# A change to a kernel

A Trainium2 kernel in Tile. Each change is traced through the code before it is run; then its result is given, and at the end why.

## The inputs

From the reference program:

~~~python
D_MODEL = 1024
BATCH = 1
SEQ = 512
DEPTH = 1
SSD_EXPAND = 2
SSD_D_INNER = SSD_EXPAND * D_MODEL
SSD_HEAD_DIM = 64
SSD_N_HEADS = SSD_D_INNER // SSD_HEAD_DIM
SSD_N_GROUPS = 4
SSD_D_STATE = 128
SSD_CONV = 4
SSD_CHUNK = 128
SSD_CONV_DIM = SSD_D_INNER + 2 * SSD_N_GROUPS * SSD_D_STATE
ATT_HEAD_DIM = 64
ATT_N_HEADS = D_MODEL // ATT_HEAD_DIM
ATT_N_KV = 4
ATT_WINDOW = 128
ATT_BLOCK = 128
ATT_SCALE = ATT_HEAD_DIM ** -0.5
ROPE_THETA = 500000.0
ROPE_DIM = ATT_HEAD_DIM // 4
MOE_N_GROUPS = 8
MOE_EXPERTS_PER_GROUP = 8
MOE_N_EXPERTS = MOE_N_GROUPS * MOE_EXPERTS_PER_GROUP
MOE_TOP_K = 2
MOE_D_FF = 256
MOE_BLOCK = 128
RMS_EPS = 1e-6
COL_Z = SSD_D_INNER
COL_XBC = SSD_CONV_DIM
COL_DT = SSD_N_HEADS
COL_Q = ATT_N_HEADS * ATT_HEAD_DIM
COL_K = ATT_N_KV * ATT_HEAD_DIM
COL_V = ATT_N_KV * ATT_HEAD_DIM
COL_GATE = D_MODEL
IN_COLS = COL_Z + COL_XBC + COL_DT + COL_Q + COL_K + COL_V + 2 * COL_GATE
DEPTH_2 = 2
N_META = 16
BLOCK_Q = 128
SB_HEADS = 16
EPS = 1e-6
def setup_inputs(seed=0):
    out = dict(first_inputs(seed))
    for name, value in second_inputs(seed + 1).items():
        if name != "x":
            out[name + "_2"] = value
    return out
def setup_inputs(seed=0):
    import zlib
    import numpy as np
    out = dict(_drawn_inputs(seed))
    spreads = {}
    factors = {'ssd_norm_g': 2.845,
     'q_norm_g': 8.0,
     'k_norm_g': 7.701,
     'sinks': 64.0,
     'b_router_group': 4.063,
     'b_router_expert': 4.328,
     'kv_norm_g_2': 2.823,
     'kv_k_norm_g_2': 6.59,
     'b_norm_g_2': 5.737,
     'b_q_norm_g_2': 5.703,
     'b_subln_g_2': 3.027}
    for name, (base, spread) in spreads.items():
        noise = np.random.default_rng([zlib.crc32(name.encode()), seed]).standard_normal(out[name].shape)
        drawn = base * np.exp(spread * noise) if base else spread * noise
        out[name] = __import__('jax').numpy.asarray(drawn.astype(out[name].dtype))
    for name, factor in factors.items():
        out[name] = (out[name] * factor).astype(out[name].dtype)
    return out
~~~

## The kernel

This version passes the check below. Parts that the changes do not touch are left out, as marked.

~~~python
# ... lines 1 to 5 stand in the diff
from concourse import mybir
F32 = mybir.dt.float32
F32R = mybir.dt.float32r
BF16 = mybir.dt.bfloat16
I32 = mybir.dt.int32
AF = mybir.ActivationFunctionType
ALU = mybir.AluOpType
AX = mybir.AxisListType
ET = mybir.EngineType
PSUM = bass.MemoryType.PSUM
DRAM = bass.MemoryType.DRAM
D = 1024
T1 = 512
T2 = 528
# ... lines 20 to 49 left out
class K:
    def __init__(self, ctx, tc, I, O):
        self.ctx, self.tc, self.nc, self.I, self.O = ctx, tc, tc.nc, I, O
        self.evac_n = 0
        self.mw, self.morder = {}, [(0, 0), (0, 1), (0, 2), (1, 0), (1, 1), (2, 0), (2, 1), (3, 0), (3, 1), (1, 2), (2, 2)] + [
            x for e in range(4, 64) for x in ((e, 0), (e, 1), (e - 1, 2))] + [(63, 2)]
        self.setup()
    def setup(self):
        tc, ctx, nc = self.tc, self.ctx, self.nc
        self.cp = ctx.enter_context(tc.tile_pool(name="cst", bufs=1))
        self.st = ctx.enter_context(tc.tile_pool(name="st", bufs=1))
        self.gp = ctx.enter_context(tc.tile_pool(name="gp", bufs=1))
        self.ps = ctx.enter_context(tc.tile_pool(name="ps", bufs=1, space=PSUM))
        self.dr = ctx.enter_context(tc.tile_pool(name="dr", bufs=1, space=DRAM))
# ... lines 64 to 71 left out
        self.xs = ExitStack()
        self.xp = self.xs.enter_context(tc.tile_pool(name="xp", bufs=1, side="right"))
# ... lines 74 to 77 left out
    NRAW, NSPL = 3, 2
    mn = 0
    def S(self, dt=F32, name="s"):
        return self.act.tile([128, self.slot], dt, tag="s", bufs=self.NS, name=name)
    def P(self, tag="m", bufs=6, name="pm"):
        return self.ps.tile([128, 512], F32, tag=tag, bufs=bufs, name=name)
    def pin(self, ins):
        return self.tc.keep_in_program_order(ins)
    @property
    def PV(self):
        k = self
        class Pinned:
            def __getattr__(self, name):
                f = getattr(k.nc.vector, name)
                return lambda *a, **kw: k.pin(f(*a, **kw))
# ... lines 93 to 99 left out
    def load(self, src, w):
        nc = self.nc
        raw = self.st.tile([128, 2112], F32, tag="raw", bufs=self.NRAW, name="raw")
        nc.sync.dma_start(raw[:, :w], src)
        return raw
    def load_split(self, src, w, K=8, raw=None, g=None):
        nc = self.nc
        raw = self.load(src, w) if raw is None else raw
        if g is not None:
            for x in (slice(0, K // 2), slice(K // 2, K)):
                r3 = raw[:, :w].rearrange("p (k c) -> p k c", k=K)[:, x]
                nc.gpsimd.tensor_tensor(r3, r3, g[:, x].unsqueeze(2).to_broadcast([128, K // 2, w // K]), op=ALU.mult)
        h = self.st.tile([128, 2112], F32R, tag="wh", bufs=self.NSPL, name="wh")
        l = self.st.tile([128, 2112], F32R, tag="wl", bufs=self.NSPL, name="wl")
        for x in (slice(0, w // 2), slice(w // 2, w)):
# ... lines 115 to 120 stand in the diff
        self.split_to(h[:, :w], l[:, :w], src, scale)
        return h, l
    def split_to(self, h, l, src, scale=None):
        nc = self.nc
        if scale is None:
            nc.scalar.activation(h, src, AF.Copy)
            nc.vector.tensor_tensor(l, src, h.bitcast(F32), op=ALU.subtract)
        else:
            nc.scalar.activation(h, src, AF.Copy, scale=scale)
            nc.vector.scalar_tensor_tensor(l, src, scale, h.bitcast(F32), op0=ALU.mult, op1=ALU.subtract)
    def mm3(self, out, ah, al, bh, bl, K=8, start=True, stop=True):
        for _ in self.mm3s(out, ah, al, bh, bl, K, K, start, stop):
            pass
    def mm3s(self, out, ah, al, bh, bl, K, step, start=True, stop=True):
        n = 3 * K
        i = 0
        for k in range(K):
            for a, b in ((ah, bh), (ah, bl), (al, bh)):
                self.mm(out, lhsT=a(k), rhs=b(k), start=start and i == 0, stop=stop and i == n - 1)
# ... lines 140 to 150 stand in the diff
            self.nc.vector.tensor_copy(out, in_)
        else:
            self.nc.scalar.activation(out, in_, AF.Copy)
    def rsqrt(self, out, ss, scale, n, name="rs", rows=128):
        nc = self.nc
        v = self.sm.tile([128, 80], F32, tag="rsv", bufs=2, name=name + "v")[0:rows, :n]
        y = self.sm.tile([128, 80], F32, tag="rsy", bufs=2, name=name + "y")[0:rows, :n]
        t = self.sm.tile([128, 80], F32, tag="rst", bufs=2, name=name + "t")[0:rows, :n]
        nc.vector.tensor_scalar(v, ss, scale, EPS, op0=ALU.mult, op1=ALU.add)
        nc.scalar.activation(y, v, AF.Ln)
        nc.scalar.activation(y, y, AF.Exp, scale=-0.5)
# ... lines 162 to 164 left out
    def bc_row(self, src, w, name):
        t = self.cp.tile([128, w], F32, name=name)
        self.nc.gpsimd.dma_start(t, bass.AP(tensor=src.tensor, offset=src.offset, ap=[[0, 128], [1, w]]))
        return t
    def small(self, src, shape, name, dt=F32):
        t = self.cp.tile(shape, dt, name=name)
        self.nc.sync.dma_start(t, src)
        return t
    def weave(self, main, fills, per_step):
        due = 0.0
        for w in main:
            due = min(due, 4.0) + (per_step if per_step is not None else w)
            while due > 0 and fills:
                c = next(fills[0], None)
                if c is None:
                    fills.pop(0)
                else:
                    due -= c
    def rest(self, fills):
        for f in fills:
            for _ in f:
                pass
# ... lines 187 to 190 left out
    def block1_body(self):
        nc, tc, I = self.nc, self.tc, self.I
# ... lines 193 to 195 left out
        for t in range(4):
            xt.append([self.S(name="xa")[:, :512] for _ in range(2)])
# ... lines 198 to 200 left out
        raw0 = [self.load(I["w_xbc"][0], 2048)]
# ... lines 202 to 218 left out
        for k in range(8):
            hh.append(self.X("hh"))
            hl.append(self.X("hl"))
            self.split_to(hh[k], hl[k], ph[k], g1[:, k:k + 1])
# ... lines 223 to 233 left out
        for name, shape in (("xbc_d", [24, 128, 512]), ("bk_d", [4, 128, 512]), ("z_d", [16, 128, 512]),
                            ("gate_d", [2, 512, 1024]), ("oT_d", [8, 128, 512])):
            setattr(self, name, self.dr.tile(shape, F32, name=name))
        self.wide = 2
        self.rest([self.dense_x(conv, 0, 4, raw0)])
        cs = self.sincos(posi)
        dq = [[self.S(name="dq") for _ in range(3)] for _ in range(4)]
        dtr = sm.tile([128, 4, 32], F32, name="dtr")
        for u in range(6):
            w = 264 if u < 4 else 256
            src = I["w_dq264"][u] if u < 4 else I["w_dq256"][u - 4]
            wh, wl = self.load_split(src, 8 * w)
            for t in range(4):
                p = self.PD()
                ts = slice(t * 128, (t + 1) * 128)
                self.mm3(p[:, :w], lambda k: hh[k][:, ts], lambda k: hl[k][:, ts], lambda k: wh[:, k], lambda k: wl[:, k])
                self.evac(dq[t][u // 2][:, (u % 2) * 256:(u % 2 + 1) * 256], p[:, :256])
# ... lines 251 to 255 left out
        fills = [self.dense_x(conv, 4, 12), self.dense_z(0, 4)]
        self.weave(self.swa(dq, qkg, snk, cs), fills, None)
        self.rest(fills)
        acc = [[None] * 2 for _ in range(4)]
        ya = [[None] * 2 for _ in range(4)]
        del hh, hl
        fills = [self.dense_z(4, 8), self.dense_g()]
        self.wide = 1
        self.weave(self.ssd(dskT, sgT, acc, ya, fills), fills, None)
        self.wide = 2
        self.rest(fills)
        x2 = [[self.S(name="x2") for _ in range(2)] for _ in range(4)]
        th = [[self.S(name="th")[:, :512] for _ in range(2)] for _ in range(4)]
# ... lines 269 to 274 left out
        N = self.norm2_prep()
# ... lines 276 to 285 left out
        step = 0
        for _ in self.ssd_out(3, self.last_norm, acc):
# ... lines 288 to 296 left out
        for n in range(4):
            wh, wl = self.load_split(I["w_out"][n], 2048)
# ... lines 299 to 322 left out
    def norm2_prep(self):
        nc, sm, I = self.nc, self.sm, self.I
        self.x2_d = self.dr.tile([512, 1024], F32, name="x2_d")
        nc.gpsimd.tensor_copy(self.ltb, self.c[:, C_LT:C_LT + 128])
        N = dict(g2=[self.S(name="g2")[:, :512] for _ in range(2)], h2={})
        for i in range(2):
            src = I["norm2_g"]
# ... lines 330 to 372 left out
        hT = []
# ... lines 374 to 406 left out
    def router(self):
        nc, pool, rt, CAP = self.nc, self.mt, self.rt, self.CAP
        lg = self.lg
        V = nc.vector
        T = lambda shape, name, dt=F32: rt.tile(shape, dt, name=name)
        K = lambda shape, name, dt=F32: pool.tile(shape, dt, name=name)
# ... lines 413 to 421 left out
        V.tensor_reduce(el, el4, axis=AX.X, op=ALU.add)
        v1, oh1, f1 = self.first_max(el, 8, "a")
        el2 = T([128, 4, 8], "el2")
        V.scalar_tensor_tensor(el2, oh1, NEG, el, op0=ALU.mult, op1=ALU.add)
        v2, oh2, f2 = self.first_max(el2, 8, "b")
        oh = T([128, 4, 8], "oh12")
        V.tensor_tensor(oh, oh1, oh2, op=ALU.add)
# ... lines 429 to 462 left out
        V.tensor_scalar(slot, rank, float(CAP), 8192.0, op0=ALU.is_ge, op1=ALU.mult)
        V.tensor_tensor(eid, eid, rank, op=ALU.add)
        V.tensor_tensor(slot, slot, eid, op=ALU.add)
# ... lines 466 to 469 left out
        V = self.PV
# ... lines 471 to 474 left out
        V.tensor_tensor(sta, cum, cnt, op=ALU.subtract)
# ... lines 476 to 482 left out
        V.tensor_reduce(pg, e, axis=AX.X, op=ALU.add)
        V.reciprocal(pg, pg)
        V.tensor_scalar(s, e2, 1.0, None, op0=ALU.add)
        V.reciprocal(s, s)
        gw = self.gw = [K([128, 4], "gw0"), K([128, 4], "gw1")]
        V.tensor_tensor(gw[0], s, pg, op=ALU.mult)
        V.tensor_tensor(gw[1], gw[0], e2, op=ALU.mult)
        ab = []
        for k in range(2):
            for t in range(4):
                A, B = [rt.tile([128, n], F32, tag="A" + x, bufs=8, name="A" + x) for x, n in (("a", CAP), ("b", 64))]
# ... lines 494 to 507 left out
        V.tensor_tensor(pos, pos, rank, op=ALU.add)
    def moe(self):
        nc, tc, I, CAP = self.nc, self.tc, self.I, self.CAP
        V = nc.vector
        pool = tc.tile_pool
        with pool(name="mt", bufs=1) as self.mt, pool(name="mr", bufs=1) as self.mr, pool(name="mp", bufs=1) as self.mp, ExitStack() as ys:
# ... lines 514 to 537 left out
            W = self.W0
            old = None
            xg = self.xgs[0]
            for e in range(64):
                g, i = divmod(e, GE)
                A = (xg[:, :, i], W)
# ... lines 544 to 550 left out
                if e < 63:
                    W = self.expert_w(e + 1)
# ... lines 553 to 598 left out
        V = self.PV
# ... lines 600 to 604 left out
        V = nc.vector
# ... lines 606 to 617 left out
    def combine_begin(self, hT):
        nc, I = self.nc, self.I
        V = nc.vector
        with self.tc.tile_pool(name="x2p", bufs=1, side="right") as xp:
            prow = self.mp.tile([128, 4, 256], F32R, tag="perm", bufs=2, name="prow").rearrange("p a b -> p (a b)").bitcast(F32)
            for k in range(2):
                pr = self.P()
                for t in range(4):
                    A = xp.tile([128, 128], F32, tag="dg", bufs=2, name="dg")
# ... lines 627 to 658 left out
    def combine(self, hT, PT):
        nc = self.nc
        V = nc.vector
        with self.tc.tile_pool(name="cb", bufs=1, side="right") as cb:
# ... lines 663 to 683 left out
    def overflow(self):
        nc, tc, I, CAP = self.nc, self.tc, self.I, self.CAP
        NB, NM = 1024 // CAP + 1, 511 // CAP + 1
        V = nc.vector
        pa, tab, ph, pq, py, po = [self.P() for _ in range(6)]
        w = self.mp.tile([128, 4, 256], F32R, tag="perm", bufs=2, name="ow").rearrange("p a b -> p (a b)").bitcast(F32)
        hid = self.mp.tile([CAP, 256], F32, tag="sg", bufs=2, name="ohid")
        hT = self.mp.tile([128, 2 * CAP], F32, tag="hT", bufs=2, name="ohT")
        xt = self.mp.tile([128, 512], F32, tag="lo", bufs=2, name="oxt")[:, :8 * CAP]
        idx = self.c[:, C_IOTA:C_IOTA + 64]
        with tc.If(self.full > CAP):
            with tc.tile_pool(name="ov", bufs=1) as ov:
# ... lines 696 to 722 left out
                for k in range(2):
# ... lines 724 to 734 left out
                    for t in range(4):
                        A = ov.tile([128, CAP], F32, tag="oA", bufs=2, name="oA")
# ... lines 737 to 745 left out
                with tc.For_i(0, n, 1) as i:
# ... lines 747 to 754 left out
                    for k, (bp, pp) in enumerate(places):
                        V.tensor_scalar(inb[k], bp, ci, None, op0=ALU.is_equal)
                        for t in range(4):
                            A = perm[t] if k == 0 else ov.tile([128, CAP], F32, tag="oA", bufs=2, name="oA")
# ... lines 759 to 789 left out
        for _ in range(n):
# ... lines 791 to 800 left out
        return pool.tile([128, 2112], F32, tag="raw", bufs=b, name="mraw")[:, :2048]
    def moe_raw(self, e, j):
        while (e, j) not in self.mw:
            self.moe_load(1)
        return self.mw.pop((e, j))
    def expert_w(self, e):
        nc = self.nc
        first = e == 0
        W = []
        for i in range(2):
            raw = self.moe_raw(e, i)
            h, l = [self.st.tile([128, 2112], F32R, tag=x, bufs=self.NSPL, name="m" + x)[:, :2048] for x in ("wh", "wl")]
            for k, c in enumerate((slice(0, 1024), slice(1024, 2048))):
# ... lines 814 to 816 left out
                eng = nc.gpsimd if first or i and (k if e == 1 else e > 2 and not k) else self.PV if e == 2 else nc.vector
# ... lines 818 to 820 left out
    def expert_m(self, A, p, i):
        xc, W = A
# ... lines 823 to 827 left out
        V = nc.vector
# ... lines 829 to 840 left out
        hT = self.mp.tile([128, 2 * CAP], F32, tag="hT", bufs=2, name="hT")
# ... lines 842 to 851 left out
        py = self.P()
# ... lines 853 to 967 left out
        self.oT = {}
# ... lines 969 to 982 left out
    def swa_scores(self, dq, qT, kT, kv, n, mask, snk):
        nc, sm = self.nc, self.sm
        k0 = 0 if n else 128
        nk = 256 - k0
        ks = slice((n - 1) * 128 + k0, (n + 1) * 128)
        qs = slice(n * 128, (n + 1) * 128)
# ... lines 989 to 1009 left out
        nm = sm.tile([128, 4], F32, tag="nm", bufs=3, name="nm")
# ... lines 1011 to 1037 left out
    def swa_values(self, dq, kv, n, w):
        nc = self.nc
        qs = slice(n * 128, (n + 1) * 128)
# ... lines 1041 to 1053 left out
    def dense_x(self, conv, u0, u1, raws=()):
# ... lines 1055 to 1064 left out
        for u in range(u0, u1):
            wh, wl = self.load_split(self.I["w_xbc"][u], 2048, raw=raws.pop(0) if raws else None)
# ... lines 1067 to 1076 left out
    def dense_z(self, u0, u1):
        nc = self.nc
        z_d = self.z_d
        for u in range(u0, u1):
            wh, wl = self.load_split(self.I["w_z"][u], 2048)
            for i in range(2):
                p = self.PD()
                cs = slice(i * 128, (i + 1) * 128)
# ... lines 1085 to 1090 left out
    def dense_g(self):
        nc = self.nc
        gate_d = self.gate_d
        for which in range(2):
            for n in range(4):
                wh, wl = self.load_split(self.I["w_gate_in"][4 * which + n], 2048)
# ... lines 1097 to 1105 left out
    def attn_out(self, ya):
# ... lines 1107 to 1119 left out
        for n in range(4):
            wh, wl = self.load_split(self.I["w_attn_out"][n], 2048)
            for t in range(4):
# ... lines 1123 to 1129 left out
                cs = slice((n % 2) * 256, (n % 2 + 1) * 256)
                nc.vector.scalar_tensor_tensor(ya[t][n // 2][:, cs], th[t][:, cs], 1.0, p[:, :256], op0=ALU.add, op1=ALU.mult)
                yield 1
    def ssd_out(self, g, st, acc):
        nc = self.nc
        yh, yl, rg = st["yh"], st["yl"], st["rg"]
        for n in range(2):
            wh, wl = self.load_split(self.I["w_ssd_out"][2 * g + n], 2048)
            wh = wh.rearrange("p (k a) c -> p k (a c)", a=2)
            wl = wl.rearrange("p (k a) c -> p k (a c)", a=2)
# ... lines 1140 to 1166 left out
    def conv_tile(self, wh, wl, i, cw):
        nc = self.nc
        p = self.PD()
        cs = slice(i * 128, (i + 1) * 128)
# ... lines 1171 to 1183 left out
    def ssd(self, dskT, sgT, acc, ya, fills):
        todo = norm = None
        G, bc = self.ssd_load(0), self.ssd_bc(0, 0)
        for g in range(4):
            for c in range(4):
                A = self.ssd_a(g, c, G)
# ... lines 1190 to 1216 left out
    def ssd_load(self, g):
        nc = self.nc
        BT, CT, Bk = self.S(name="BT"), self.S(name="CT"), self.S(name="Bk")
        xs = [self.S(name="xs") for _ in range(4)]
# ... lines 1221 to 1226 left out
    def ssd_bc(self, g, c):
        out = []
        for hf in range(2):
            out.append(self.S(name="bc")[:, :512])
            src = self.acT[8 * g + 4 * hf:8 * g + 4 * hf + 4, c * 128:(c + 1) * 128]
            self.nc.sync.dma_start(out[hf].rearrange("p (j d) -> p j d", d=128), src.partition_broadcast(128))
        return out
    def ssd_a(self, g, c, G):
# ... lines 1235 to 1239 left out
        A = {}
        p = self.P()
        for i in range(4):
            nc.tensor.transpose(p[:, i * 128:(i + 1) * 128], G["xs"][i][:, ct], self.ident)
# ... lines 1244 to 1271 left out
    def ssd_b(self, g, c, G, A, dskT):
# ... lines 1273 to 1277 left out
        py = self.P()
# ... lines 1279 to 1287 left out
        if c < 3:
            pst = self.P()
            nc.tensor.matmul(pst, lhsT=G["Bk"][:, ct], rhs=A["xde"], start=True, stop=True)
            new = self.S(name="prev")[:, :512]
# ... lines 1292 to 1297 left out
        for i in range(4):
            x = G["xs"][i][:, ct]
            nc.vector.scalar_tensor_tensor(x, x, dskT[:, 4 * g + i:4 * g + i + 1],
                                           py[:, i * 128:(i + 1) * 128], op0=ALU.mult, op1=ALU.add)
    def ssd_norm(self, g, G, sgT):
# ... lines 1303 to 1305 left out
        for i in range(4):
            y = G["xs"][i][:, :512]
            z = G["z"].pop(0)
# ... lines 1309 to 1311 left out
            if sq is None:
# ... lines 1313 to 1316 left out
            h, l = self.split(y, scale=sgT[:, ti:ti + 1])
            yh.append(h)
            yl.append(l)
        return dict(yh=yh, yl=yl, sq=sq)
    def ssd_rms(self, st):
        nc, sm = self.nc, self.sm
        sq = st.pop("sq")
# ... lines 1324 to 1329 left out
        st["rg"] = rg
# ... lines 1331 to 1336 left out
    H = ((0, 256), (256, 528))
    HX = ((16, 272), (272, 528))
    def block2_body(self, hT):
        nc, I = self.nc, self.I
# ... lines 1341 to 1344 left out
        nc.scalar.activation(ge, self.c[:, C_GE:C_GE + 128], AF.Copy)
        nc.scalar.activation(lt, self.c[:, C_LT:C_LT + 128], AF.Copy)
        self.ge, self.lt = ge, lt
        self.tc.keep_in_program_order(nc.scalar.preload_act_table_set("natural_log_exp_and_others"))
        with self.tc.tile_pool(name="la", bufs=1) as self.la:
            hT, N = self.layer_a(hT, gcol["a_norm_g"], gcol["mlp_g0"])
        N = self.mlp(hT, N, 0)
        del hT
        with self.tc.tile_pool(name="wtp", bufs=1) as self.wtp:
            hT, N = self.layer_b(N, gcol["b_norm_g"], gcol["kv_norm_g"], gcol["mlp_g1"])
        self.mlp(hT, N, 1)
    def norm_begin(self, g, d=None, cols=(0, T2)):
        return {"g": g, "d": d, "xs": ([], []), "acc": [None, None], "cols": slice(*cols)}
    def norm_tile(self, N, k, h):
        nc = self.nc
        c = N["cols"]
        if N["d"] is not None:
# ... lines 1362 to 1366 left out
        if N["acc"][x] is None:
# ... lines 1368 to 1371 left out
    def norm_split(self, N, k, h):
        c = N["cols"]
        xh, xl = self.S(F32R, name="hh"), self.S(F32R, name="hl")
        g = N["g"]
        self.split_to(xh[:, c], xl[:, c], h[:, c], None if g is None else g[:, k:k + 1])
        N["xs"][0].append(xh)
        N["xs"][1].append(xl)
    def norm_end(self, N, tiles, row=True):
        nc, sm = self.nc, self.sm
        V = nc.vector
# ... lines 1382 to 1385 left out
        if row:
            v, y, t = self.S(name="rmv"), self.S(name="rb"), self.S(name="rmt")
            for a, b in self.H:
# ... lines 1389 to 1401 left out
        for i, (a, b) in enumerate(tiles):
            nc.tensor.matmul(pc[0:b - a, i:i + 1], lhsT=acc[:, a:b], rhs=self.ones[:, 0:1], start=True, stop=True)
        full = [i for i, (a, b) in enumerate(tiles) if b - a == 128]
        V.tensor_copy(ss[:, full[0]:full[-1] + 1], pc[:, full[0]:full[-1] + 1])
        for i, (a, b) in enumerate(tiles):
            if i not in full:
                V.tensor_copy(ss[0:b - a, i:i + 1], pc[0:b - a, i:i + 1])
        self.rsqrt(rc, ss, 1.0 / D, n)
        return y, rc
    def proj_T(self, W, xs, i, spans, done):
        wh, wl = W
        xh, xl = xs
        cs = slice(i * 128, (i + 1) * 128)
        for a, b in spans:
            p = self.PD()
# ... lines 1417 to 1422 stand in the diff
        xh, xl = xs
        a, b = tile_
        p = self.PD()
        self.mm3(p[0:b - a, :256], lambda k: xh[k][:, a:b], lambda k: xl[k][:, a:b], lambda k: wh[:, k], lambda k: wl[:, k])
        done(p[0:b - a, :256])
    KB = [(0, 128), (128, 256), (256, 384), (384, 512), (512, 528)]
    def layer_a(self, hT, g, g1):
        V = self.nc.vector
        h_d = self.H_d("h_d")
        N = self.norm_begin(g, h_d)
# ... lines 1433 to 1469 stand in the diff
        self.rest([self.out_proj(self.I["a_w_o"], 6, 8, [x[0] for x in o], [x[1] for x in o], ho["h"], self.H, 0, hT, N)])
# ... lines 1471 to 1482 stand in the diff
    def H_d(self, name):
        return self.dr.tile([8, 128, 528], F32, name=name)
    def H8(self, name="hT"):
        return self.hp.tile([128, T2], F32, tag="h", bufs=8, name=name)
    def unspill(self, d, k, h):
        self.nc.sync.dma_start(h, d[k])
        return h
# ... lines 1490 to 1496 stand in the diff
                cs = slice(i * 128, (i + 1) * 128)
                for a, b in spans:
# ... lines 1499 to 1537 stand in the diff
        a, o = slice(64 * (j % 2), 64 * (j % 2) + 64), slice(64 - 64 * (j % 2), 128 - 64 * (j % 2))
        q, k = S["q"][j // 2], S["k"][j // 2]
        qs, ks = [self.la.tile([128, T2], F32R, tag="qk", bufs=7, name=x) for x in ("qs", "ks")]
# ... lines 1541 to 1570 stand in the diff
        lo = 64 * (j % 2)
        k0, k1 = self.KB[b]
        nk, n = k1 - k0, T2 - k0
        qs, ks, kl = S["qk", j]
        st = 0 if b < 2 else 256
        z, t = self.S(name="zs"), self.S(name="zt")
# ... lines 1577 to 1588 stand in the diff
                x = a + nk
            if x < e:
                V.tensor_copy(z[0:nk, x - st:e - st], p[0:nk, x - w0:e - w0])
        zz, tt = z[0:nk, pad:pad + n], t[0:nk, pad:pad + n]
# ... lines 1593 to 1604 stand in the diff
        hg, j = head
        z, sh, sl, st, pad, nk, n = S.pop(("a", j, b))
        if b == 4:
            self.R = [self.P(), self.P()]
        R = self.R
        vv = S["v"][b][0:nk, :, j]
        halves = ((0, 0, 256), (1, 256, 528)) if b < 2 else ((1, 256, 528),)
        first = {4: (1,), 1: (0,)}.get(b, ())
        last = b == 0
        for i, a, e in halves:
            for x, m in enumerate((sh, sl)):
                self.mm(R[i][:, :e - a], lhsT=self.ge[0:nk], rhs=m[0:nk, a - st:e - st],
                        start=i in first and x == 0, stop=x == 1, skip_group_check=True)
        for i, a, e in halves:
            x = max(a, self.KB[b][0])
            V.tensor_tensor(z[0:nk, x - st:e - st], z[0:nk, x - st:e - st], R[i][0:nk, x - a:e - a], op=ALU.subtract)
        zh, zl = self.S(F32R, name="zh"), self.S(F32R, name="zl")
        if pad:
# ... lines 1623 to 1631 stand in the diff
                for x, m in enumerate((sh, sl)):
                    self.mm(R[i][:, :e - a], lhsT=self.lt[0:nk], rhs=m[0:nk, a - st:e - st], start=False, stop=False, skip_group_check=True)
        def values():
            if b == 4:
                self.o = [self.P(), self.P()]
            o = self.o
            for i, a, e in halves:
                for x in (1, 0) if last else (0, 1):
# ... lines 1640 to 1651 stand in the diff
        nc, I = self.nc, self.I
        V = nc.vector
        last = layer == 1
        tl = [(16 + 128 * i, 144 + 128 * i) for i in range(4)]
        xs = N["xs"]
        spans = self.HX if last else self.H
        off = spans[0][0]
        w = spans[-1][1] - off
        N1 = None if last else self.norm_begin(None, self.H_d("h_d"))
        self.wide = 2
        for c in range(4):
            hid = ([], [])
            for u in range(4):
                W = self.load_split(I["mlp_w_in"][layer, 4 * c + u], 2048)
                for i in range(2):
                    h, l = self.S(F32R, name="vh"), self.S(F32R, name="vl")
                    hid[0].append(h)
                    hid[1].append(l)
# ... lines 1670 to 1674 left out
                    for _ in self.proj_T(W, xs, i, spans, done):
                        pass
                    self.split_to(h[:, :w], l[:, :w], r[:, :w])
                if c == 0 and u == 1:
# ... lines 1679 to 1682 left out
                    else:
# ... lines 1684 to 1686 left out
                        acc = [self.S(name="acc") for _ in range(8)]
                if last and c == 0 and u == 2:
                    acc = [[self.S(name="acc")[:, :512] for _ in range(2)] for _ in range(4)]
                    for t, (a, b) in enumerate(tl):
                        for i in range(2):
# ... lines 1692 to 1694 left out
                            self.evac(acc[t][i], p)
            if c == 3:
                del xs
            for u in range(4):
                W = self.load_split(I["mlp_w_out"][layer, 4 * c + u], 2048)
                if last:
                    for t in range(4):
# ... lines 1702 to 1704 left out
                        self.proj_tok(W, hid, (128 * t, 128 * t + 128), done)
                        if c == 3 and u % 2:
                            nc.sync.dma_start(self.O[128 * t:128 * t + 128, 512 * (u // 2):512 * (u // 2) + 512], acc[t][u // 2])
                else:
                    for i in range(2):
                        k = 2 * u + i
                        d, h = acc[k], hT[k]
                        def done(s, p):
                            x = slice(*s)
                            if c == 0:
                                self.evac(d[:, x], p)
# ... lines 1716 to 1719 left out
                        for _ in self.proj_T(W, hid, i, spans, done):
                            pass
# ... lines 1722 to 1730 left out
    def layer_b(self, N, bg, kvg, g1):
        nc, I = self.nc, self.I
        V = nc.vector
        xs, h_d = N["xs"], N["d"]
# ... lines 1735 to 1742 left out
        V.tensor_scalar(qg, qg, 0.125, None, op0=ALU.mult)
        qT = [self.H8("qT")[:, :512] for _ in range(8)]
        kT = [self.S(name="kT") for _ in range(8)]
        vt = [[None] * 2 for _ in range(5)]
        def q_half(half):
            tk = []
            return (self.qk_proj(I["b_w_q"], half, xs, self.XT[1:], tk, bg),
                    self.qk_prep(tk, self.XT[1:], half, r, qg, qT, 1, 16))
        def k_half(half, late=None):
            tk = []
            return (self.qk_proj(I["kv_w"], half, xs, self.XT, tk, kvg, late),
                    self.qk_prep(tk, self.XT, half, r, kg, kT, 0, 0))
        def both(a, b):
            for x in a:
                next(b, None)
                yield x
            yield from b
        proj, prep = k_half(0, late)
        self.rest([proj])
        proj, prep2 = q_half(0)
        self.rest([both(proj, prep), both(self.v_tok(0, xs, r, vt, kvg), prep2)])
        proj, prep = k_half(1)
        proj2, prep2 = q_half(1)
        fills = [self.v_tok(1, xs, r, vt, kvg), proj, both(proj2, prep), both(self.v_tok(2, xs, r, vt, kvg), prep2),
                 self.v_tok(3, xs, r, vt, kvg)]
        names = list(fills)
        oh, ol = [], []
        ho = []
# ... lines 1771 to 1773 left out
        def out_early():
            for k in range(8):
                ho.append(self.unspill(h_d, k, self.H8() if k < 4 else self.S(name="hS")))
            yield from self.out_proj(I["b_w_o"], 0, 4, oh, ol, ho, ((0, 256), (256, 512)), 16)
        def attn():
            todo, outs = [], []
            def step():
# ... lines 1781 to 1809 left out
        hT = [ho[k] if k < 4 else self.H8() for k in range(8)]
        self.wide = 2
        N = self.norm_begin(g1, cols=(16, T2))
# ... lines 1813 to 1815 left out
    def v_tok(self, u, xs, r, vt, g):
        V = self.nc.vector
        rc = r["c"]
        W = self.load_split(self.I["kv_w"][4 + u], 2048, g=g)
# ... lines 1820 to 1828 left out
        nc, sm, I = self.nc, self.sm, self.I
        V = nc.vector
# ... lines 1831 to 1836 left out
        V.tensor_reduce(s, pr, axis=AX.X, op=ALU.add)
# ... lines 1838 to 1840 left out
        V.tensor_scalar(lam, lam, init, None, op0=ALU.add)
# ... lines 1842 to 1844 left out
    def qk_proj(self, wsrc, half, xs, tiles, tk, g, late=None):
        for b in tiles:
            tk.append(self.S(name="tk")[:, :512])
        for u in range(2):
            W = self.load_split(wsrc[2 * half + u], 2048, g=g)
# ... lines 1850 to 1859 left out
        V = nc.vector
# ... lines 1861 to 1889 left out
    def diff_scores(self, h, i, qT, kT, lam):
        nc, sm = self.nc, self.sm
        V = nc.vector
# ... lines 1893 to 1898 left out
        nm = sm.tile([128, 2], F32, tag="dnm", bufs=3, name="dnm")
        dd = sm.tile([128, 2], F32, tag="ddd", bufs=3, name="ddd")
        ps = {}
# ... lines 1902 to 1929 left out
    def diff_T(self, h, i, w):
# ... lines 1931 to 1934 left out
        qs = slice(i * 128, (i + 1) * 128)
# ... lines 1936 to 1944 left out
        V = nc.vector
# ... lines 1946 to 1963 left out
        V.tensor_tensor(t, r, r, op=ALU.mult)
        V.scalar_tensor_tensor(t, sq, -0.5, t, op0=ALU.mult, op1=ALU.mult)
        V.scalar_tensor_tensor(r, t, 1.5, r, op0=ALU.add, op1=ALU.mult)
        V.tensor_tensor(r, o, r, op=ALU.mult)
# ... lines 1968 to 1971 left out
def units(w, width=256):
    K, N = w.shape
# ... lines 1974 to 2016 left out
    for n, src in (("a_norm_g", "a_norm_g_2"), ("kv_norm_g", "kv_norm_g_2"), ("b_norm_g", "b_norm_g_2")):
# ... lines 2018 to 2049 left out
~~~

## The check

Each version is built for the chip and then run in the instruction-level simulator with its race detector on. The run must end, and the outputs must be finite and agree with the reference within bounds. A version can fail by a data race, a semaphore race, a deadlock, NaN or inf, wrong values, a read of memory that it has not written, or a refusal by the build. The simulator fills memory that was never written with NaN and refuses most reads of bytes that still belong to an earlier tile. Tile gives a tile its slot at its first write; tiles of one tag take their slots in the order in which the code first writes them, while other ready work may be reordered; a deadlock over slots is found when the kernel is built.

## Change 1, to the kernel above

~~~diff
--- before.py
+++ after.py
@@ -1,5 +1,5 @@
 import math
-from contextlib import ExitStack
+from contextlib import ExitStack, contextmanager
 import numpy as np
 import concourse.bass as bass
 import concourse.tile as tile
@@ -115,6 +115,34 @@
             nc.scalar.activation(h[:, x], raw[:, x], AF.Copy)
             nc.vector.tensor_tensor(l[:, x], raw[:, x], h[:, x].bitcast(F32), op=ALU.subtract)
         return h[:, :w].rearrange("p (k c) -> p k c", k=K), l[:, :w].rearrange("p (k c) -> p k c", k=K)
+    def ahead(self, units):
+        self.units = units
+        self.unit = None
+        self.start_unit()
+    def start_unit(self):
+        self.unit = None
+        if self.units:
+            src, w, K = self.units.pop(0)
+            raw = self.load(src, w)
+            h = self.st.tile([128, 2112], F32R, tag="wh", bufs=self.NSPL, name="wh")
+            l = self.st.tile([128, 2112], F32R, tag="wl", bufs=self.NSPL, name="wl")
+            def pieces():
+                for i in range(0, w, w // 4):
+                    x = slice(i, i + w // 4)
+                    self.nc.scalar.activation(h[:, x], raw[:, x], AF.Copy)
+                    self.nc.vector.tensor_tensor(l[:, x], raw[:, x], h[:, x].bitcast(F32), op=ALU.subtract)
+                    yield
+            self.unit = [t[:, :w].rearrange("p (k c) -> p k c", k=K) for t in (h, l)], pieces()
+    def tick(self):
+        if self.unit is not None:
+            next(self.unit[1], None)
+    def take(self):
+        W, p = self.unit
+        for _ in p:
+            pass
+        self.start_unit()
+        return W
+    unit = None
     def split(self, src, w=T1, scale=None, eng="v"):
         nc = self.nc
         h, l = self.S(F32R, name="xh"), self.S(F32R, name="xl")
@@ -140,11 +168,23 @@
                 i += 1
             if k % step == step - 1:
                 yield
-    ppe = False
     def mm(self, *a, **kw):
-        x = self.nc.tensor.matmul(*a, **kw)
-        if self.ppe:
-            self.pin(x)
+        self.nc.tensor.matmul(*a, **kw)
+    @contextmanager
+    def in_order(self, *engines):
+        nc, pin = self.nc, self.pin
+        class Engine:
+            def __init__(self, e):
+                self.e = e
+            def __getattr__(self, name):
+                f = getattr(self.e, name)
+                return lambda *a, **kw: pin(f(*a, **kw))
+        class Core:
+            def __getattr__(self, name):
+                return Engine(getattr(nc, name)) if name in engines else getattr(nc, name)
+        self.nc = Core()
+        yield
+        self.nc = nc
     def evac(self, out, in_):
         self.evac_n += 1
         if self.evac_n % 2:
@@ -1417,6 +1457,8 @@
             for x, _ in enumerate(self.mm3s(p[:, :b - a], lambda k: wh[:, k, cs], lambda k: wl[:, k, cs], lambda k: xh[k][:, a:b], lambda k: xl[k][:, a:b], 8, 4)):
                 if x:
                     done((a, b), p[:, :b - a])
+                else:
+                    self.tick()
                 yield 0.5
     def proj_tok(self, W, xs, tile_, done):
         wh, wl = W
@@ -1433,37 +1475,49 @@
         for k in range(8):
             self.norm_tile(N, k, hT[k])
         xs = N["xs"]
-        self.o_d = self.dr.tile([8, 128, 528], F32, name="o_d")
+        self.o_d = self.dr.tile([2, 8, 128, 528], F32, name="o_d")
         r = {}
         def late():
             r["k"], r["c"] = self.norm_end(N, self.KB)
             r["q"] = self.S(name="rq")
             V.tensor_scalar(r["q"], r["k"], 0.125, None, op0=ALU.mult)
         sets = [{} for _ in range(4)]
+        W = self.I["a_w_o"]
+        self.ahead([(self.I["a_w_qkv"][i + hg], 2048, 8) for hg in range(4) for i in (0, 4, 8)] + [(W[u][:, :1536], 1536, 6) for u in range(4)]
+                   + [(W[u][:, 1536:], 512, 2) for u in range(4)])
         self.rest([self.qkv(0, xs, r, sets[0], late)])
         del hT, N
         ho = {}
         heads = [(hg, j) for hg in range(4) for j in range(4)]
-        fills = []
-        self.ppe = True
-        self.late_v = None
+        pin = self.in_order("tensor")
+        pin.__enter__()
+        fills = [self.qkv(hg, xs, r, sets[hg]) for hg in (1, 2, 3)]
+        self.late_v, self.late_a, self.o67 = [], None, []
+        o = []
+        def loads(k0, k1):
+            for k in range(k0, k1):
+                o.append(self.load_o(k))
+                yield 0.2
         for t in range(17):
             hg, j = heads[t] if t < 16 else (4, 0)
-            if j == 0:
+            if 0 < hg < 4 and j < 2:
+                while ("ready", "v")[j] not in sets[hg]:
+                    if next(fills[0], None) is None:
+                        fills.pop(0)
+            if t == 13:
                 self.rest(fills)
-                if hg < 3:
-                    fills = [self.qkv(hg + 1, xs, r, sets[hg + 1])]
-            if hg == 3 and j == 0:
                 del xs
                 r.clear()
-            if hg == 3 and j == 1:
-                fills = [self.out_early(h_d, ho)]
-            self.weave(self.sb_pair(sets, heads[t - 1] if t else None, heads[t] if t < 16 else None, heads[t + 1] if t < 15 else None), fills, 0.6)
-        self.late_v()
-        self.late_v = None
-        self.ppe = False
+                fills = [loads(2, 6), self.out_early(h_d, ho, o)]
+            if t == 12 and 2:
+                fills.insert(0, loads(0, 2))
+            self.weave(self.sb_pair(sets, heads[t - 1] if t else None, heads[t] if t < 16 else None, heads[t + 1] if t < 15 else None), fills, 0.55)
+        for f in self.late_v:
+            f()
         self.rest(fills)
-        o = [self.load_o(k) for k in (6, 7)]
+        pin.__exit__(None, None, None)
+        o = self.o67
+        self.oT = None
         hT = [self.H8() for _ in range(8)]
         self.wide = 2
         N = self.norm_begin(g1)
@@ -1471,12 +1525,14 @@
         self.wide = 0
         return hT, N
     def load_o(self, k):
-        o = self.S(name="oTr")
-        self.nc.sync.dma_start(o, self.o_d[k])
-        return self.split(o, w=528)
-    def out_early(self, h_d, ho):
-        yield 1
-        o = [self.load_o(k) for k in range(6)]
+        o = [self.S(name="oTr") for _ in range(2)]
+        for x in range(2):
+            self.nc.sync.dma_start(o[x], self.o_d[x, k])
+        return self.add_o(o, self.nc.vector)
+    def add_o(self, o, eng):
+        eng.tensor_tensor(o[0], o[0], o[1], op=ALU.add)
+        return self.split(o[0], w=528)
+    def out_early(self, h_d, ho, o):
         yield 1
         ho["h"] = [self.unspill(h_d, k, self.S(name="hS")) for k in range(8)]
         yield from self.out_proj(self.I["a_w_o"], 0, 6, [x[0] for x in o], [x[1] for x in o], ho["h"], self.H, 0)
@@ -1490,7 +1546,7 @@
     def out_proj(self, src, k0, k1, xh, xl, hT, spans, off, out=None, N=None):
         V = self.nc.vector
         for u in range(4):
-            wh, wl = self.load_split(src[u][:, 256 * k0:256 * k1], 256 * (k1 - k0), k1 - k0)
+            wh, wl = self.take() if self.unit is not None else self.load_split(src[u][:, 256 * k0:256 * k1], 256 * (k1 - k0), k1 - k0)
             for i in range(2):
                 h = hT[2 * u + i]
                 d = (out or hT)[2 * u + i]
@@ -1499,39 +1555,42 @@
                     p = self.PD()[:, :b - a]
                     for x, _ in enumerate(self.mm3s(p, lambda k: wh[:, k, cs], lambda k: wl[:, k, cs], lambda k: xh[k][:, a:b], lambda k: xl[k][:, a:b], k1 - k0, (k1 - k0) // 2)):
                         if not x:
+                            self.tick()
                             yield 0.0625 * (k1 - k0)
                     V.tensor_tensor(d[:, a + off:b + off], p, h[:, a + off:b + off], op=ALU.add)
                     if b == spans[-1][1] and N is not None:
                         self.norm_tile(N, 2 * u + i, d)
                     yield 0.0625 * (k1 - k0)
     def qkv(self, hg, xs, r, out, late=None):
-        V = self.nc.vector
         for nm, base in (("q", 0), ("k", 4)):
-            W = self.load_split(self.I["a_w_qkv"][base + hg], 2048)
+            W = self.take()
             out[nm] = []
             for i in range(2):
                 t = self.H8(nm + "T")
                 out[nm].append(t)
                 def done(s, p):
                     if r:
-                        V.tensor_tensor(t[:, s[0]:s[1]], p, r[nm][:, s[0]:s[1]], op=ALU.mult)
+                        self.nc.vector.tensor_tensor(t[:, s[0]:s[1]], p, r[nm][:, s[0]:s[1]], op=ALU.mult)
                     else:
                         self.evac(t[:, s[0]:s[1]], p)
                 yield from self.proj_T(W, xs, i, self.H, done)
             if not r:
                 late()
                 for t in out[nm]:
-                    V.tensor_tensor(t, t, r[nm], op=ALU.mult)
+                    self.nc.vector.tensor_tensor(t, t, r[nm], op=ALU.mult)
         out["ready"] = True
-        W = self.load_split(self.I["a_w_qkv"][8 + hg], 2048)
-        out["v"] = [self.S(F32R, name="v")[:, :512].rearrange("p (h x d) -> p x h d", h=4, x=2) for _ in self.KB]
+        W = self.take()
+        v = [self.S(F32R, name="v")[:, :512].rearrange("p (h x d) -> p x h d", h=4, x=2) for _ in self.KB]
         rc = r["c"]
         for b, tl in enumerate(self.KB):
             n = tl[1] - tl[0]
             def done(p):
-                h, l = [out["v"][b][0:n, x] for x in range(2)]
+                h, l = [v[b][0:n, x] for x in range(2)]
                 self.split_to(h, l, p.rearrange("p (h d) -> p h d", h=4), rc[0:n, b:b + 1])
             self.proj_tok(W, xs, tl, done)
+            self.tick()
+            if b == 4:
+                out["v"] = v
             yield 1
     def sb_split(self, S, j):
         nc = self.nc
@@ -1541,30 +1600,45 @@
         if j % 2 == 0:
             S["kl"] = self.la.tile([128, T2], F32R, tag="qk", bufs=7, name="kl")
         kl = S["kl"]
+        S["qk", j] = qs, ks, kl
         nc.scalar.activation(qs[a], q[a], AF.Copy)
         nc.gpsimd.tensor_tensor(qs[o], q[a], qs[a].bitcast(F32), op=ALU.subtract)
+        yield
         nc.scalar.activation(ks[a], k[a], AF.Copy)
         nc.scalar.activation(ks[o], k[a], AF.Copy)
         nc.gpsimd.tensor_tensor(kl[a], k[a], ks[a].bitcast(F32), op=ALU.subtract)
-        S["qk", j] = qs, ks, kl
     def sb_pair(self, sets, old, new, nxt):
         if new is not None and ("qk", new[1]) not in sets[new[0]]:
-            self.sb_split(sets[new[0]], new[1])
+            for _ in self.sb_split(sets[new[0]], new[1]):
+                pass
+        more = iter(())
         for b in (4, 3, 2, 1, 0):
-            v = None
+            v = a = None
             if old is not None:
                 v = self.sb_b(sets[old[0]], old, b)
                 next(v)
             if new is not None:
-                self.sb_a(sets[new[0]], new[1], b)
-            if b == 2 and nxt is not None and "ready" in sets[nxt[0]]:
-                self.sb_split(sets[nxt[0]], nxt[1])
+                a = self.sb_a(sets[new[0]], new[1], b)
+                next(a)
+            if self.late_a is not None:
+                next(self.late_a, None)
+            if v is not None:
+                next(v)
+            if a is not None:
+                next(a)
+            self.late_a = a
+            if v is not None:
+                next(v)
+            if b == 3 and nxt is not None and "ready" in sets[nxt[0]]:
+                more = self.sb_split(sets[nxt[0]], nxt[1])
+            next(more, None)
             yield 1
-            if self.late_v is not None:
-                self.late_v()
-                self.late_v = None
+            if len(self.late_v) > 1:
+                self.late_v.pop(0)()
             if v is not None:
-                self.late_v = next(v)
+                self.late_v.append(next(v))
+        for _ in more:
+            pass
     def sb_a(self, S, j, b):
         nc = self.nc
         V = nc.vector
@@ -1577,12 +1651,20 @@
         sh, sl = self.S(F32R, name="sph"), self.S(F32R, name="spl")
         pad = k0 - st
         mask = self.c[0:nk, C_SBM:C_SBM + nk]
+        ps = []
         spans = [(k0, 256), (256, 528)] if b < 2 else [(k0, 528)]
         for a, e in spans:
             w0 = a if b == 4 else max(st if a < 256 else 256, min(a, e - 256))
             p = self.P()
             self.mm(p[0:nk, :e - w0], lhsT=ks[:, k0:k1], rhs=qs[:, w0:e], start=True, stop=False)
             self.mm(p[0:nk, :e - w0], lhsT=kl[lo:lo + 64, k0:k1], rhs=qs[lo:lo + 64, w0:e], start=False, stop=True)
+            ps.append((p, a, e, w0))
+        S["a", j, b] = (z, sh, sl, st, pad, nk, n)
+        if pad:
+            nc.gpsimd.memset(sh[0:nk, 0:pad].bitcast(F32), 0.0)
+            nc.gpsimd.memset(sl[0:nk, 0:pad].bitcast(F32), 0.0)
+        yield
+        for p, a, e, w0 in ps:
             x = a
             if a == k0:
                 V.tensor_tensor(z[0:nk, a - st:a - st + nk], p[0:nk, a - w0:a - w0 + nk], mask, op=ALU.add)
@@ -1593,12 +1675,9 @@
         V.tensor_scalar(tt, zz, 40.0, None, op0=ALU.min)
         nc.scalar.activation(tt, tt, AF.Exp)
         nc.scalar.activation(tt, tt, AF.Ln, bias=1.0)
+        yield
         V.tensor_tensor(tt, tt, zz, op=ALU.max)
-        if pad:
-            nc.gpsimd.memset(sh[0:nk, 0:pad].bitcast(F32), 0.0)
-            nc.gpsimd.memset(sl[0:nk, 0:pad].bitcast(F32), 0.0)
         self.split_to(sh[0:nk, pad:pad + n], sl[0:nk, pad:pad + n], tt)
-        S["a", j, b] = (z, sh, sl, st, pad, nk, n)
     def sb_b(self, S, head, b):
         nc = self.nc
         V = nc.vector
@@ -1623,9 +1702,11 @@
             nc.gpsimd.memset(zh[0:nk, 0:pad].bitcast(F32), 0.0)
             nc.gpsimd.memset(zl[0:nk, 0:pad].bitcast(F32), 0.0)
         zc = slice(pad, pad + n)
+        yield
         nc.scalar.activation(z[0:nk, zc], z[0:nk, zc], AF.Exp)
+        yield
         nc.scalar.activation(zh[0:nk, zc], z[0:nk, zc], AF.Copy)
-        nc.gpsimd.tensor_tensor(zl[0:nk, zc], z[0:nk, zc], zh[0:nk, zc].bitcast(F32), op=ALU.subtract)
+        (V if hg == 3 and j == 3 else nc.gpsimd).tensor_tensor(zl[0:nk, zc], z[0:nk, zc], zh[0:nk, zc].bitcast(F32), op=ALU.subtract)
         yield
         if not last:
             for i, a, e in halves:
@@ -1640,12 +1721,22 @@
                     self.mm(o[i][0:64 if x else 128, :e - a], lhsT=vv[:, 0] if x else vv, rhs=(zh, zl)[x][0:nk, a - st:e - st],
                             start=i in first and not x, stop=last and not x, skip_group_check=True)
             if last:
+                h = 4 * hg + j
+                if h > 11:
+                    r = slice(64 * (h % 2), 64 * (h % 2) + 64)
+                    if h % 2 == 0:
+                        self.oT = [self.S(name="oT") for _ in range(2)]
+                    for i, (a, e) in enumerate(self.H):
+                        for x in range(2):
+                            self.evac(self.oT[x][r, a:e], o[i][64 * x:64 * x + 64, :e - a])
+                    if h % 2:
+                        self.o67.append(self.add_o(self.oT, V))
+                    return
                 oT = self.S(name="oT")
                 for i, (a, e) in enumerate(self.H):
-                    nc.scalar.activation(oT[0:64, a:e], o[i][64:128, :e - a], AF.Copy)
-                    V.tensor_tensor(oT[0:64, a:e], o[i][0:64, :e - a], oT[0:64, a:e], op=ALU.add)
-                h = 4 * hg + j
-                nc.sync.dma_start(self.o_d[h // 2, 64 * (h % 2):64 * (h % 2) + 64], oT[0:64])
+                    self.evac(oT[:, a:e], o[i][:, :e - a])
+                for x in range(2):
+                    nc.sync.dma_start(self.o_d[x, h // 2, 64 * (h % 2):64 * (h % 2) + 64], oT[64 * x:64 * x + 64])
                 self.o = None
         yield values
     def mlp(self, hT, N, layer):
~~~

### Trace

1. Hunks in order.
- Import: `contextmanager`.
- `ahead`/`start_unit`/`tick`/`take`: weight prefetch on tags `raw` (3 slots), `wh`, `wl` (2 each).
- `mm` loses `ppe`; `in_order` pins every `nc.tensor` call.
- `proj_T`: `tick()` mid-group.
- `layer_a`: `o_d` becomes `[2, 8, 128, 528]`; unit list of 20; new fill schedule; `o67`.
- `load_o`/`add_o`/`out_early`: two `oTr` tiles summed.
- `out_proj`, `qkv`: `take()`; `out["v"]` set at b == 4.
- `sb_split`, `sb_a`, `sb_b`: more yields; the `sh`/`sl` memset and `S["a", ...]` move ahead of the first yield.
- `sb_pair`: new interleave; `late_a`; `late_v` becomes a list, one step deeper.
- `values`: PSUM `o` evacuated whole; heads 12 to 15 kept in `oT`.

2. Unit order. The list holds q, k, v of hg 0 to 3 (i = 0, 4, 8), then four 1536-wide units, then four 512-wide ones. `qkv` takes three each, in order. `self.rest(fills)` at t = 13 ends every `qkv` before `out_early` takes four units; the final `out_proj(…, 6, 8, …)` takes the last four. After the twentieth take, `self.unit = None`, so `layer_b` falls back to `load_split`. Pieces of 512, 384 and 128 columns cover w. Shapes match k1 − k0 = 6 and 2.

3. Slots of `wh`/`wl`. `take` finishes unit n, then creates n+1, written by ticks during the use of n. Its slot held n−1, whose readers are traced before the take of n. Two slots suffice.

4. Trace order in `sb_pair`, step b: sb_b part 1 (ge matmuls reading `sh`, `sl`; subtract), sb_a part 1 (score matmuls), `late_a`, sb_b Exp, sb_a part 2, sb_b split, yield, older `late_v`, lt matmuls. `late_a` of (head, b) holds `split_to(sh, sl, tt)` and runs one step later. Does a reader come first? `sb_b` reads (head, b) in the next pair. For b = 4: written at b = 3 of its own pair, read at b = 4 of the next. For b = 0: written at b = 4 of the next pair, read at b = 0 of that pair. Each write precedes its read; at t = 16 `late_a` still runs at b = 4.

5. Pad memsets. pad = k0 − st is 256, 128, 0, 128, 0 for b = 4 to 0. The memset covers `[0:pad]`, the split `[pad:pad+n]`, and st + pad + n = 528. The ge reads `a - st:e - st` lie inside that range.

6. `self.o` across pairs. `values` runs two steps late but first in, first out. values(head, 0) runs at step b = 3 of the next pair; values(next, 4) runs at b = 2 and only then rebinds `self.o`. `R` is captured as a local at each `sb_b` start, and lt for b is traced before ge for b−1, as before. At the end, `for f in self.late_v` runs the last two entries.

7. PSUM tag `m`, `bufs=6`, by first write. Pair with old = A, new = B, and Z the head before A. Tile `o[1]` is first written at values b = 4 and `o[0]` at values b = 1; `R[1]` at ge b = 4 and `R[0]` at ge b = 1.
- Entering b = 4: oZ1 live. oZ0 is written by values(Z, 1) at the end of this step. Previous R are released after the subtract at b = 0. Live: oZ1, R1, p = 3; p is read in part 2; then oZ0.
- b = 3: oZ0, oZ1, R1, p = 4; values(Z, 0) evacuates both.
- b = 2: R1, p, then oA1 = 3.
- b = 1: R1, R0, oA1, two p = 5.
- b = 0: the same 5.
The peak is 5 of 6. `PD` is in lines left out; `self.wide` there is unchanged by the diff, and each fill group is read out by the fill itself. A fill suspended mid-group holds one tile, which gives 6 at most even on tag `m`. No cycle follows from these counts.

8. Fill pacing and tag `h` (`bufs=8`). Fills are now one list of three `qkv` generators, at 0.55 per step and 2.75 per pair. One `qkv` costs 2 × 2 × 2 × 1.0 = 8 for q and k, plus 5 for v, which is 13, or about 4.7 pairs.
- hg 1 runs from t = 0; "ready" comes near t = 2.9; by the end of t = 3 about 11 units are done. At t = 5 about 13.75 are done, so v is set, and hg 2 begins at the end of t = 4.
- `H8` tiles: 4 per group. hg 0 and hg 1 fill the 8 slots, after the incoming `hT` are released by their norm and spill readers. hg 2's first q tile, written by `done` near the end of t = 4, needs a slot of hg 0. The last read of hg 0's q/k is `sb_split` for head (0, 3), traced at t = 2, b = 3 and 2. Those slots are free in time.
- hg 2 is ready at 21 units, near t = 7.6. At t = 7, b = 3 about 20.4 units are done, so it is not ready, and the split falls back to the start of t = 8 after the `while` forces "ready". At t = 9 about 24.75 are done, and the `while` forces v to 26.
- hg 3's q writes start during t = 9 and need hg 1's slots, last read at t = 6. At t = 12 "ready" is forced (26 + 8.25 ≈ 34), and v at t = 13.
The references in `sets` stay, but release follows the traced accessors. The order has no cycle on `h`.

9. Tag `qk`, `bufs=7`. The split for the next head now starts at b = 3 instead of b = 2. Live: qs, ks, kl of the current head plus qs, ks, kl of the next, which is 6. The previous head's score matmuls ended in the earlier pair. Within 7.

10. `o_d` reads. values(head h, 0) is traced at t = h + 2, step b = 3. `loads(0, 2)` at t = 12 reads heads 0 to 3, written by t = 5. `loads(2, 6)` at t = 13 is the tight one: k = 5 needs head 11, whose store is traced at t = 13, b = 3.
- `weave` starts with due = 0. After b = 4's yield, due = 0.55, and each load costs 0.2: k = 2 leaves 0.35, k = 3 leaves 0.15, k = 4 leaves −0.05.
- k = 4 needs heads 8 and 9, stored at t = 10 and 11.
- The generator resumes after b = 4's yield. At b = 3 the code runs up to `yield 1`, and `self.late_v.pop(0)()` comes after that yield. So at b = 3's yield the values that have run are those popped after b = 4's yield.

11. Queue contents. After pair t = 12 (old = 11), `late_v` holds values(11, 1) and values(11, 0): an append follows each pop, and the length stays 2. At t = 13, after b = 4's yield, values(11, 1) is popped. At b = 3's yield, due = −0.05 + 0.55 = 0.5 > 0, so `weave` calls `next(fills[0])` and runs `load_o(5)`. values(11, 0), with `nc.sync.dma_start(self.o_d[x, h // 2, 64 * (h % 2):…]`, is traced only after that yield. So `dma_start(o[x], self.o_d[x, 5])` is traced before head 11's store to rows 64:128. Tile takes dependencies from trace order, so the load precedes that write. Rows 0:64 (head 10, stored at t = 12) are written; rows 64:128 of `o_d[0, 5]` and `o_d[1, 5]` have never been written. Nothing in the printed lines holds the load back.

12. What follows. The DRAM tile is live and its own, so the bytes are not an earlier tile's unless its space was reused. The simulator fills unwritten memory with NaN. If no read of it is refused, `add_o` sums it, `split` carries it, and `out_proj` contracts over those 64 partitions with k = 5, so NaN reaches every `h` column and the output. The order is the same on every schedule.

13. Remaining places. `evac(self.oT[x][r, a:e], o[i][64 * x:…])` shifts partitions by 64, which the removed ScalarE copy did too; each has a single input. `o[i]` rows 64:128 are written by the x = 0 matmuls. `add_o` has both inputs at partition 0. Tag `s` holds more live tiles; `NS` is in lines left out.

14. Weighing. The certain fault is step 11: `load_o(5)` reads the half of `o_d[:, 5]` that head 11 has not stored. A slot deadlock on `s` would be met earlier, at build, but the printed lines do not show one. The stated behaviour for never-written memory is a NaN fill, so the failure is forecast to show as NaN; a refusal of the read itself is the second reading.

Verdict before the run: it produces NaN or inf (chance of passing: 7 in 100).

### Result

The version produced NaN or inf.

~~~text
NonfiniteError: o_d_15121 has 33792 nan elements, 50%
~~~

## Trying a fix

Step 11 found this fault. The message's `o_d` and its 33792 = 64 × 528 NaN elements, 50% of one [128, 528] read, are rows 64:128 of k = 5, loaded before head 11's store. `loads` has to wait until `values` has traced that store.

~~~diff
--- before.py
+++ after.py
@@ -1494,7 +1494,10 @@
         fills = [self.qkv(hg, xs, r, sets[hg]) for hg in (1, 2, 3)]
         self.late_v, self.late_a, self.o67 = [], None, []
+        self.stored = 0
         o = []
         def loads(k0, k1):
             for k in range(k0, k1):
+                while self.stored < 2 * k + 2:
+                    yield 0.5
                 o.append(self.load_o(k))
                 yield 0.2
@@ -1738,4 +1741,5 @@
                 for x in range(2):
                     nc.sync.dma_start(self.o_d[x, h // 2, 64 * (h % 2):64 * (h % 2) + 64], oT[64 * x:64 * x + 64])
+                self.stored = h + 1
                 self.o = None
         yield values
~~~

At t = 13, b = 3, `stored` is 11 and k = 5 needs 12, so the generator yields; `values` then stores head 11, and the load follows at b = 2. Earlier loads find their heads stored. No tile is added, but `out_early` starts a few steps later, which shifts first writes on tag `s`. A slot deadlock or a later fault hidden by the NaN remains possible, though the build passed with a nearly equal order. Chance of passing: 84 in 100.

The patched version passed the check.

The pass confirms the cause: with the `stored` guard, `load_o(5)` waits for head 11's store, and the NaN is gone. The patch cures the fault, whatever the pacing of `weave`. The k = 5 load and the start of `out_early` move later by one step: the start does not move by "a few steps", as was written before the run. The `h_d` reloads need no such guard, and the patched version was not run on a chip.

## Why change 1 failed

Tile derives dependencies from the order in which the code is traced, so a load traced before a store never waits for it.

In the earlier kernel `late_v` was one step deep, and `out_early` began with `yield 1`. The store of head 11 was therefore traced after b = 4's yield, before any load ran at b = 3's yield.

A chip would read stale HBM bytes into the projection (not run).

The trace in hindsight. Step 11 decided it, on the counts of step 10, which hold.

Step 8 is false in its pacing. `weave` restarts at `due = 0.0` and overshoots, so a pair does 3 units while `qkv` fills, not "2.75 per pair".
- "About 11" by the end of t = 3 is 12, and "13.75" at t = 5 is 15.
- At t = 7, b = 3, "20.4 … not ready" is 22 units, with "ready" already set.
- v of hg 2 is set during t = 8, not forced at t = 9.
- hg 3's q writes start in t = 8, not "during t = 9".
- hg 2 begins at b = 3's yield of t = 4, not "at the end of t = 4".
- Nothing is forced for hg 3: "ready" is set at b = 3's yield of t = 11, and v at the last yield of t = 12.

Steps 7 and 13 rested on left-out `PD` and `NS`; the failing version was built and ran, and the patched version passed, which settles the slot doubts for both.

To carry over. When a change deepens a deferred-call queue or moves a DRAM reload into an interleaved generator, count the yields, or guard the load as the patch does, so that the last store into each slice is traced before the load of that slice.
